# A change to a kernel

A Trainium2 kernel in Tile. Each change is traced through the code before it is run; then its result is given, and at the end why.

## The inputs

From the reference program:

~~~python
D_MODEL = 2048
BATCH = 1
SEQ = 256
DEPTH = 2
N_EVEN = (DEPTH + 1) // 2
N_ODD = DEPTH // 2
NORM_EPS = 1e-6
NEG_INF = -1e30
ROPE_THETA = 10000.0
D_FF = 4 * D_MODEL
NSA_HEADS = 8
NSA_KV_HEADS = 2
NSA_GROUP = NSA_HEADS // NSA_KV_HEADS
NSA_DH = 128
CMP_LEN = 32
CMP_STRIDE = 16
SLC_LEN = 64
SLC_TOPN = 16
WIN = 512
Q_BLOCK = 128
SLC_FORCE = 1e4
NSA_W = NSA_HEADS * NSA_DH
NSA_KV_W = NSA_KV_HEADS * NSA_DH
NSA_COLS = NSA_W + 6 * NSA_KV_W + 3 * NSA_HEADS
RW_HEADS = 16
RW_DH = 64
RW_W = RW_HEADS * RW_DH
RW_DECAY_LORA = 96
RW_A_LORA = 96
RW_G_LORA = 256
RW_LNX_EPS = 64e-5
RW_COLS = 3 * RW_W + RW_DECAY_LORA + RW_A_LORA + RW_G_LORA
LRU_W = 1024
LRU_BLOCKS = 8
LRU_BW = LRU_W // LRU_BLOCKS
CONV_W = 4
LRU_C = 8.0
HG_HEADS = 8
HG_DK = 128
HG_DV = 128
HG_KW = HG_HEADS * HG_DK
HG_VW = HG_HEADS * HG_DV
HG_CHUNK = 64
EVEN_COLS = NSA_COLS + RW_COLS
ODD_COLS = 2 * LRU_W + 2 * HG_KW + 2 * HG_VW
MIX_EVEN = NSA_W + RW_W
MIX_ODD = LRU_W + HG_VW
~~~

The reference program's inputs, by name, type and shape:

~~~text
x: float32 [1, 256, 2048]
norm_mix: float32 [2, 2048]
norm_mlp: float32 [2, 2048]
w_ff1: float32 [2, 2048, 8192]
w_ff2: float32 [2, 8192, 2048]
w_in_a: float32 [1, 2048, 6104]
w_out_a: float32 [1, 2048, 2048]
nsa_qk_gain: float32 [1, 4, 128]
nsa_cmp_w: float32 [1, 2, 32, 128, 128]
nsa_cmp_pe: float32 [1, 2, 32, 128]
rw_mu: float32 [1, 3520]
rw_w0: float32 [1, 1024]
rw_w2: float32 [1, 96, 1024]
rw_a0: float32 [1, 1024]
rw_a2: float32 [1, 96, 1024]
rw_g2: float32 [1, 256, 1024]
rw_k_k: float32 [1, 1024]
rw_k_a: float32 [1, 1024]
rw_r_k: float32 [1, 16, 64]
rw_lnx_w: float32 [1, 1024]
rw_lnx_b: float32 [1, 1024]
w_in_b: float32 [1, 2048, 6144]
w_out_b: float32 [1, 2048, 2048]
lru_conv_w: float32 [1, 4, 1024]
lru_conv_b: float32 [1, 1024]
lru_wa: float32 [1, 8, 128, 128]
lru_ba: float32 [1, 1024]
lru_wx: float32 [1, 8, 128, 128]
lru_bx: float32 [1, 1024]
lru_lambda: float32 [1, 1024]
hg_lb: float32 [2, 1024]
hg_norm: float32 [1, 1024]
~~~

## The kernel

This version passes the check below. Parts that the changes do not touch are left out, as marked.

~~~python
import math
from contextlib import ExitStack
import numpy as np
import concourse.bass as bass
import concourse.tile as tile
from concourse import mybir
from concourse._compat import with_exitstack
F32 = mybir.dt.float32
F32R = mybir.dt.float32r
U32 = mybir.dt.uint32
AF = mybir.ActivationFunctionType
ALU = mybir.AluOpType
AX = mybir.AxisListType
PSUM = bass.MemoryType.PSUM
DRAM = bass.MemoryType.DRAM
P = 128
T = 256
D = 2048
KT = D // P
NEG = -1.0e30
EPS = 1e-6
DECAY = -math.exp(-0.5)
SCALE = 128.0 ** -0.5
LN_EXP = "natural_log_exp_and_others"
_PAR = [
# ... lines 26 to 31 left out
_CON = [
# ... lines 33 to 36 left out
def _cols(spec):
    at, out = 0, {}
    for name, n in spec:
        out[name] = (at, at + n)
        at += n
    return out, at
PAR, NPAR = _cols(_PAR)
CON, NCON = _cols(_CON)
HG_LEVELS = (1, 2, 4, 8, 16, 32)
# ... lines 46 to 65 left out
):
    nc = tc.nc
    V, A, M, G = nc.vector, nc.scalar, nc.tensor, nc.gpsimd
    cst = ctx.enter_context(tc.tile_pool(name="cst", bufs=1))
    wraw = ctx.enter_context(tc.tile_pool(name="wraw", bufs=4))
    wspl = ctx.enter_context(tc.tile_pool(name="wspl", bufs=2))
    big = ctx.enter_context(tc.tile_pool(name="big", bufs=4))
    ev = ctx.enter_context(tc.tile_pool(name="ev", bufs=2))
    pmm = ctx.enter_context(tc.tile_pool(name="pmm", bufs=2, space=PSUM))
    pg = ctx.enter_context(tc.tile_pool(name="pg", bufs=2, space=PSUM))
    dram = ctx.enter_context(tc.tile_pool(name="dram", bufs=1, space=DRAM))
    par = cst.tile([P, NPAR], F32, name="par")
    con = cst.tile([P, NCON], F32, name="con")
    A.preload_act_table_set(LN_EXP)
    nc.scalar.dma_start(par, params)
    def p_(name, j=None, n=1):
        a, b = PAR[name]
        return par[:, a:b] if j is None else par[:, a + j : a + j + n]
    def c_(name):
        a, b = CON[name]
        return con[:, a:b]
    ident, bones, ones = c_("ident"), c_("bones"), c_("ones")
    epst = cst.tile([P, 4], F32, name="epst")
# ... lines 89 to 93 left out
    def bank(name, tag="ga"):
        return pg.tile([P, 512], F32, tag=tag, name=name)
    def half_of(pool, name):
        return pool.tile([P, 8, 512], F32R, tag="half", name=name)
    def operand(pool, name):
        return [t[:, k] for t in (half_of(pool, f"{name}_{h}") for h in range(2)) for k in range(8)]
    def load(src, h, name, pool=None):
        raw = (pool or wraw).tile([P, 8, P], F32, tag="raw", name=f"raw_{name}_{h}")
        nc.sync.dma_start(raw, src[:, h * 1024 : (h + 1) * 1024].rearrange("p (b c) -> p b c", c=P))
        return raw
    def split(raw, h, name):
        wh = wspl.tile([P, 8, P], F32R, tag="wh", name=f"wh_{name}_{h}")
        A.copy(wh, raw)
        wl = wspl.tile([P, 8, P], F32R, tag="wl", name=f"wl_{name}_{h}")
        V.tensor_sub(wl, raw, wh)
        return wh, wl
    def stream(src, name, pool=None):
        out = []
        for h in range(2):
            with tc.high_priority():
                out.append(split(load(src, h, name, pool if h else None), h, name))
        return out
    def behind():
        return tc.high_priority(-120)
    def mm3(ps, wh, wl, mv, first, last, folded=False):
        if folded:
            M.matmul(ps[:, :T], wh, mv[:, :T], start=first, stop=False)
            M.matmul(ps[:, :T], wh, mv[:, T:], start=False, stop=False)
        else:
            M.matmul(ps, wh, mv, start=first, stop=False)
        M.matmul(ps[:, :T], wl, mv[:, :T], start=False, stop=last)
    def narrow(name):
        ps = bank(f"nar_{name}")
        tc.keep_in_program_order(M.matmul(ps[:, 0:P], ident[0:64], ident[0:64], start=True, stop=True))
    def unit(src, mv, name, folded=False, tag=None, parts=None, pool=None, part_at=None):
        ps = bank(f"mm_{name}", tag) if tag else pmm.tile([P, 512], F32, tag="mm", name=f"mm_{name}")
        parts = parts or stream(src, name, pool)
        for k in range(KT):
            wh, wl = parts[k // 8]
            if k == part_at:
                M.matmul(ps, wh[:, k % 8], mv[k], start=False, stop=False)
                narrow(name)
                tc.keep_in_program_order(M.matmul(ps[:, :T], wl[:, k % 8], mv[k][:, :T], start=False, stop=False))
                continue
            mm3(ps, wh[:, k % 8], wl[:, k % 8], mv[k], k == 0, k == KT - 1, folded)
        return ps
    def evac(ps, name):
        t = ev.tile([P, T], F32, tag="t", name=f"t_{name}")
        s = ev.tile([P, T], F32, tag="s", name=f"s_{name}")
        with tc.high_priority():
            A.copy(t, ps[:, T:])
            V.tensor_add(s, ps[:, :T], t)
        return s
    def sigmoid(dst, src, bias=0.0):
        V.tensor_scalar(dst, src, bias, -80.0, op0=ALU.add, op1=ALU.max)
        A.activation(dst, dst, AF.Exp, scale=-1.0)
        A.activation(dst, dst, AF.Ln, bias=one_b[: dst.shape[0]])
        A.activation(dst, dst, AF.Exp, scale=-1.0)
    def act_set(name):
        return tc.keep_in_program_order(A.preload_act_table_set(name))
    def split_to(dst, src):
        A.copy(dst[:, :T], src)
        V.tensor_sub(dst[:, T:], src, dst[:, :T])
    def rsqrt_of(dst, src, scale, bias, name, pool):
        l = pool.tile([src.shape[0], src.shape[1]], F32, tag="rsl", name=f"l_{name}", bufs=2 if pool.name == "pn" else 1)
        A.activation(l, src, AF.Ln, bias=bias[: src.shape[0]], scale=scale)
        A.activation(dst, l, AF.Exp, scale=-0.5)
    def prepare(hx, j, x, gain):
        A.activation(hx[j][:, :T], x, AF.Copy, scale=p_(gain, j))
        V.scalar_tensor_tensor(hx[j][:, T:], x, p_(gain, j), hx[j][:, :T], ALU.mult, ALU.subtract)
    def square_sum(acc, j, x, name):
        if j == 0:
            A.activation(acc, x, AF.Square)
            return
        sq = ev.tile([P, T], F32, tag="sq", name=f"sq_{name}_{j}")
        A.activation(sq, x, AF.Square)
        V.tensor_add(acc, acc, sq)
    def rstd_of(acc, name):
        ps = bank(f"ms_{name}")
        M.matmul(ps[:, :T], ones, acc, start=True, stop=True)
        v = ev.tile([P, T], F32, tag="t", name=f"v_{name}")
        V.tensor_scalar(v, ps[:, :T], 1.0 / D, EPS, op0=ALU.mult, op1=ALU.add)
        r0 = ev.tile([P, T], F32, tag="s", name=f"r0_{name}")
        rsqrt_of(r0, v, 1.0, zero_b, name, ev)
        q = ev.tile([P, T], F32, tag="sq", name=f"q_{name}")
        V.tensor_mul(q, r0, r0)
        V.scalar_tensor_tensor(q, q, -0.5, v, ALU.mult, ALU.mult)
        r = ev.tile([P, T], F32, tag="rstd", name=f"rstd_{name}")
        V.scalar_tensor_tensor(r, q, 1.5, r0, ALU.add, ALU.mult)
        return r
    zer = cst.tile([P, 1], F32, name="zer")
    G.memset(zer, 0.0)
    zero_b = zer
    def norm(name):
        acc = ev.tile([P, T], F32, tag="acc", name=f"acc_{name}", bufs=1)
        hx = operand(big, f"hx_{name}")
        return acc, hx
    def touch(acc, hx, j, x, gain, name):
        prepare(hx, j, x, gain)
        square_sum(acc, j, x, name)
    def layer0_mix():
        with ExitStack() as st:
            mx = st.enter_context(tc.tile_pool(name="mx", bufs=1))
            acc, hx = norm("a0")
            rwp_d = dram.tile([P, 8, 4, 512], F32, name="rwp_d")
            pm_d = dram.tile([P, 8, 4, 2, P], F32, name="pm_d")
            wts = mx.tile([P, 8, 4], F32, name="wts", bufs=1)
            z_d = dram.tile([P, 32, 32], F32, name="z_d")
            gate = mx.tile([P, T], F32, name="gate", bufs=1)
            nb = mx.tile([P, 32, 32], F32, name="nb", bufs=1)
            yr = half_of(big, "yr")
            cw = big.tile([P, 4, 8, P], F32, tag="half", name="cw")
            def load_cw(w):
                nc.sync.dma_start(cw.rearrange("p b l e -> p b (l e)"), cmp_w[w].rearrange("b p n -> p b n"))
            with tc.tile_pool(name="pa", bufs=1) as pa:
                xi = [pa.tile([P, 8, T], F32, tag="rwp", name=f"xi_{i}", bufs=2) for i in range(2)]
                raws = []
                first = []
                with tc.high_priority(10**6):
# ... lines 213 to 219 left out
                    def squares(i):
                        sq = pa.tile([P, 4, T], F32, tag="pm", name=f"sq_a0_{i}", bufs=2)
                        A.activation(sq, xi[i // 2][:, 4 * (i % 2) : 4 * (i % 2) + 4], AF.Square)
                        V.tensor_add(sq[:, 0:2], sq[:, 0:2], sq[:, 2:4])
                        if i == 0:
                            V.tensor_add(acc, sq[:, 0], sq[:, 1])
                        else:
                            V.tensor_add(sq[:, 0], sq[:, 0], sq[:, 1])
                            V.tensor_add(acc, acc, sq[:, 0])
                    parts = []
                    for i in range(2):
# ... lines 231 to 236 left out
                    parts = [split(raws[2], 0, "i0_1")]
                    squares(1)
                    parts.append(split(raws[3], 1, "i0_1"))
                    first.append(unit(None, hx, "i0_1", parts=parts))
                    squares(2)
                    squares(3)
                    rstd = rstd_of(acc, "a0")
                first.append(unit(w_in0[2], hx, "i0_2", tag="ga"))
                first.append(unit(w_in0[3], hx, "i0_3", tag="gb"))
                rwkv_a(pa, gate, hx, scaled_by(rstd), rwp_d, pm_d, wts, nb, first, load_cw)
            with tc.tile_pool(name="pb", bufs=1) as pb, tc.tile_pool(name="pn", bufs=1) as pn:
                rw_solve(pb, nb, z_d)
                rwkv_b(pb, rwp_d, pm_d, z_d, wts, yr)
                kv = nsa_keys(pn, mx, hx, scaled_by(rstd), gate, cw, load_cw)
                yn = half_of(big, "yn")
                for j in range(8):
                    nsa_head(pn, mx, hx, scaled_by(rstd), kv, j, yn)
        return [t[:, k] for t in (yn, yr) for k in range(8)]
    def scaled_by(rstd, folded=False):
        def scaled(ps, out, name):
            if folded:
                with tc.high_priority():
                    V.tensor_mul(out, ps[:, :T], rstd)
            else:
                s = evac(ps, name)
                V.tensor_mul(out, s, rstd)
        return scaled
    def rwkv_a(pa, gate, hx, scaled, rwp_d, pm_d, wts, nb, first, load_cw):
        def tl(tag, shape=(P, T), bufs=1, name=None):
            return pa.tile(list(shape), F32, tag=tag, name=name or tag, bufs=bufs)
        def shifted(u, name, mu, out, rows=P):
            ub = tl("ub", (P, T + 1), 3, name=f"ub_{name}")
            G.memset(ub[:, 0:1], 0.0)
            scaled(first[u] if u < 4 else unit(w_in0[u], hx, f"i0_{u}"), ub[:, 1:], name)
            d = tl("d", bufs=2, name=f"d_{name}")
            V.tensor_sub(d[:rows], ub[:rows, 0:T], ub[:rows, 1:])
            V.scalar_tensor_tensor(out[:rows], d[:rows], p_("mu", mu)[:rows], ub[:rows, 1:], ALU.mult, ALU.add)
            return ub
        wl = tl("wl")
        ubw = shifted(0, "wl", 24, wl, 96)
        al = tl("al")
        shifted(1, "al", 25, al, 96)
        th = tl("th")
        sigmoid(gate[96:120], ubw[96:120, 1:])
        act_set("tanh_and_derivative")
        tc.keep_in_program_order(A.activation(th[:96], wl[:96], AF.Tanh))
        act_set(LN_EXP)
        sgl = tl("sgl", (P, 2, T))
        for i in range(2):
            gl = tl("gl", bufs=2, name=f"gl_{i}")
            shifted(2 + i, f"gl{i}", 26 + i, gl)
            sigmoid(sgl[:, i], gl)
        for j in range(8):
            if j == 4:
                load_cw(0)
            bk_ = lambda name: bank(name, ("ga", "gb", "gc")[j % 3])
            rwp = tl("rwp", (P, 4, 512), 2, name=f"rwp_{j}")
            ar = rwp[:, :, 0:128].rearrange("p c (w t) -> p c w t", w=2)
            pm = tl("pm", (P, 4, 2, P), 2, name=f"pm_{j}")
            js = slice(j * P, (j + 1) * P)
            w2j = tl("w2j", (P, P), 2, name=f"w2_{j}")
            nc.scalar.dma_start(w2j[:96], rw_w2[:, js])
            a2j = tl("a2j", (P, P), 2, name=f"a2_{j}")
            nc.scalar.dma_start(a2j[:96], rw_a2[:, js])
            ps = bk_(f"lora_{j}")
            M.matmul(ps[:, :T], w2j[:96], th[:96], start=True, stop=True)
            sg = tl("sg", bufs=2, name=f"sg_{j}")
            sigmoid(sg, ps[:, :T], bias=p_("w0", j))
            ps2 = bk_(f"lora2_{j}")
            M.matmul(ps2[:, :T], a2j[:96], al[:96], start=True, stop=True)
            aa = tl("aa", bufs=2, name=f"aa_{j}")
            sigmoid(aa, ps2[:, :T], bias=p_("a0", j))
            cs = tl("cs", bufs=2, name=f"cs_{j}")
            V.tensor_tensor_scan(cs, c_("reset"), sg, 0.0, ALU.mult, ALU.add)
            wi = tl("wi", name=f"wi_{j}")
            A.activation(wi, cs, AF.Exp, scale=-DECAY)
            w = tl("w", name=f"w_{j}")
            A.activation(w, cs, AF.Exp, scale=DECAY)
            wx = tl("wx", name=f"wx_{j}")
            V.tensor_sub(cs, cs, sg)
            A.activation(wx, cs, AF.Exp, scale=DECAY)
            A.copy(wts[:, j], w.rearrange("p (c t) -> p c t", c=4)[:, :, 63])
            r = tl("r", bufs=2, name=f"r_{j}")
            shifted(4 + 3 * j, f"r{j}", j, r)
            k = tl("k", bufs=2, name=f"k_{j}")
            shifted(5 + 3 * j, f"k{j}", 8 + j, k)
            vb = tl("vb", (P, 64 + T), 2, name=f"vb_{j}")
            G.memset(vb[:, 0:64], 0.0)
            v = vb[:, 64:]
            shifted(6 + 3 * j, f"v{j}", 16 + j, v)
            with behind():
                V.tensor_mul(ar[:, :, 1], r.rearrange("p (c t) -> p c t", c=4), w.rearrange("p (c t) -> p c t", c=4))
                sq = tl("tm", bufs=2, name=f"ksq_{j}")
                A.activation(sq, k, AF.Square, scale=p_("k_k", j))
                pss = bk_(f"kss_{j}")
                M.matmul(pss[:, :T], bones, sq, start=True, stop=True)
                ssm = tl("tm", bufs=2, name=f"ssm_{j}")
                V.tensor_scalar_max(ssm, pss[:, :T], 1e-24)
                rs = tl("rs", name=f"krs_{j}")
                rsqrt_of(rs, ssm, 1.0, zero_b, f"k{j}", pa)
                kkn = tl("kkn", name=f"kkn_{j}")
                V.scalar_tensor_tensor(kkn, k, p_("k_k", j), rs, ALU.mult, ALU.mult)
                V.scalar_tensor_tensor(
                    ar[:, :, 0], kkn.rearrange("p (c t) -> p c t", c=4), -1.0,
                    wx.rearrange("p (c t) -> p c t", c=4), ALU.mult, ALU.mult)
                bk = tl("bk", (P, 4, 2, 64), 2, name=f"bk_{j}")
                wi4 = wi.rearrange("p (c t) -> p c t", c=4)
                V.tensor_mul(kkn, kkn, aa)
                V.tensor_mul(bk[:, :, 0], kkn.rearrange("p (c t) -> p c t", c=4), wi4)
                kf = tl("kf", name=f"kf_{j}")
                V.tensor_scalar(kf, aa, 1.0, p_("k_a", j), op0=ALU.subtract, op1=ALU.mult)
                V.scalar_tensor_tensor(kf, kf, 1.0, k, ALU.add, ALU.mult)
                V.tensor_mul(bk[:, :, 1], kf.rearrange("p (c t) -> p c t", c=4), wi4)
                rk = tl("tm", bufs=2, name=f"rk_{j}")
                V.scalar_tensor_tensor(rk, r, p_("r_k", j), kf, ALU.mult, ALU.mult)
                psb = bk_(f"bon_{j}")
                M.matmul(psb[:, :T], bones, rk, start=True, stop=True)
                bv = tl("kf", name=f"bv_{j}")
                V.tensor_mul(bv, psb[:, :T], v)
                g2j = tl("g2j", (P, 2, P), 2, name=f"g2_{j}")
                nc.scalar.dma_start(g2j, rw_g2[:, :, j * P : (j + 1) * P])
                psg = bk_(f"gg_{j}")
                for i in range(2):
                    M.matmul(psg[:, :T], g2j[:, i], sgl[:, i], start=i == 0, stop=i == 1)
                pg4 = psg[:, :T].rearrange("p (c t) -> p c t", c=4)
                A.activation(rwp[:, :, 448:512], pg4, AF.Copy, scale=p_("lnx_w", j))
                V.scalar_tensor_tensor(
                    rwp[:, :, 384:448], bv.rearrange("p (c t) -> p c t", c=4), p_("lnx_b", j), pg4, ALU.add, ALU.mult)
                ptv = bk_(f"ptv_{j}")
                ptb = bk_(f"ptb_{j}")
                for c in range(4):
                    M.transpose(ptv[:, c * P : (c + 1) * P], vb[:, c * 64 : c * 64 + P], ident)
                    M.transpose(ptb[:, c * P : (c + 1) * P], bk[:, c], ident)
                A.copy(rwp[:, :, 256:384], ptv.rearrange("p (c t) -> p c t", c=4))
                A.copy(rwp[:, :, 128:256], ptb.rearrange("p (c t) -> p c t", c=4))
                pps = [bk_(f"pair_{j}_{q}") for q in range(2)]
                for c in range(4):
                    for q in range(2):
                        hs = slice(q * 64, q * 64 + 64)
                        M.matmul(pps[q][:, c * P : (c + 1) * P], bk[hs, c], ar[hs, c], start=True, stop=True)
                for q in range(2):
                    V.tensor_mul(
                        pm[:, :, q], pps[q].rearrange("p (s t) -> p s t", s=4),
                        c_("pair")[:, None, :].to_broadcast([P, 4, P]))
                G.dma_start(pm_d[:, j], pm)
                for i in range(2):
                    G.dma_start(
                        nb[i * 64 + j * 8 : i * 64 + j * 8 + 8],
                        pm_d[32 * i : 32 * i + 32, j, :, :, 32 * i : 32 * i + 32].rearrange("s c h t -> (c h) s t"))
                G.dma_start(rwp_d[:, j], rwp)
    def rw_solve(pb, nb, z_d):
        for s in range(1, 31):
            n = 31 - s
            tmp = pb.tile([P, 2, T], F32, tag="y", name=f"ztmp_{s}")
            tv = tmp.rearrange("p r t -> p (r t)")[:, : s * n].rearrange("p (r t) -> p r t", t=n)
            V.tensor_mul(
                tv, nb[:, 0:s, s : s + 1].to_broadcast([P, s, n]),
                nb[:, s : s + 1, s + 1 : 32].to_broadcast([P, s, n]))
            V.tensor_add(nb[:, 0:s, s + 1 : 32], nb[:, 0:s, s + 1 : 32], tv)
        G.memset(nb.rearrange("p r t -> p (r t)")[:, 0 : 1024 : 33], 1.0)
        G.dma_start(z_d, nb)
    def rwkv_b(pb, rwp_d, pm_d, z_d, wts, yr):
        def tl(tag, shape, bufs=1, name=None):
            return pb.tile(list(shape), F32, tag=tag, name=name or tag, bufs=bufs)
        inv_ = [tl(f"inv{i}", (P, 8, 64)) for i in range(2)]
        xv_ = [tl(f"xv{i}", (P, 4, P)) for i in range(2)]
        s_ = [tl(f"s{i}", (P, 4, P)) for i in range(2)]
        for t in inv_ + xv_ + s_:
            G.memset(t, 0.0)
        zv = z_d.rearrange("(i j c q) r t -> i c q r j t", i=2, j=8, c=4)
        for c, b in ((c, b) for c in range(4) for b in range(2)):
            inv, xv, s = inv_[b], xv_[b], s_[b]
            js = slice(4 * b, 4 * b + 4)
            n_ = f"{c}_{b}"
            tag = "gb" if b else "ga"
            inv8 = inv.rearrange("p (j q) t -> p j q t", q=2)
            for i in range(2):
                for q in range(2):
                    G.dma_start(inv8[32 * i : 32 * i + 32, :, q, 32 * i : 32 * i + 32], zv[i, c, q, :, js])
            pm = tl("pm", (P, 4, 2, P), 2, name=f"pmc_{n_}")
            G.dma_start(pm, pm_d[:, js, c])
            rw = tl("rw", (P, 4, 512), 2, name=f"rw_{n_}")
            G.dma_start(rw, rwp_d[:, js, c])
            G.memset(rw[0:64, :, 256:384], 0.0)
            pm8 = pm.rearrange("p j q t -> p (j q) t")
            zat = tl("zat", (64, 8, 32), name=f"zat_{n_}")
            V.transpose(zat[0:32], inv[0:32, :, 0:32])
            psh = bank(f"psh_{n_}", tag)
            for n in range(8):
                M.matmul(psh[32:64, n * 32 : (n + 1) * 32], pm8[0:32, n, 32:64], zat[0:32, n], start=True, stop=True)
            A.copy(zat[32:64].rearrange("p n t -> p (n t)"), psh[32:64, 0:256])
            psf = bank(f"psf_{n_}", tag)
            for n in range(8):
                M.matmul(psf[0:32, n * 32 : (n + 1) * 32], zat[32:64, n], inv[32:64, n, 32:64], start=True, stop=True)
            A.copy(inv[0:32, :, 32:64], psf[0:32, 0:256].rearrange("p (n t) -> p n t", n=8))
            ac, rc, uv = rw[:, :, 0:64], rw[:, :, 64:128], rw[:, :, 256:384]
            psx = bank(f"psx_{n_}", tag)
            for r in range(4):
                if c:
                    M.matmul(psx[0:64, r * P : (r + 1) * P], ac[:, r], s[:, r], start=True, stop=False)
                for h in range(2):
                    M.matmul(psx[0:64, r * P + h * 64 : r * P + h * 64 + 64], pm[:, r, h, 0:64],
                             uv[:, r, h * 64 : h * 64 + 64], start=c == 0, stop=c == 0 or h == 1)
            A.copy(xv[0:64].rearrange("p r t -> p (r t)"), psx[0:64])
            psu = bank(f"psu_{n_}", tag)
            for r in range(4):
                for h in range(2):
                    M.matmul(psu[0:64, r * P + h * 64 : r * P + h * 64 + 64], inv[:, 2 * r + h],
                             xv[:, r, h * 64 : h * 64 + 64], start=True, stop=True)
            A.copy(uv[0:64], psu[0:64].rearrange("p (r t) -> p r t", r=4))
            psy = bank(f"psy_{n_}", tag)
            for r in range(4):
                for h in range(2):
                    o = psy[h * 64 : h * 64 + 64, r * 64 : r * 64 + 64]
                    if c:
                        M.matmul(o, s[:, r, h * 64 : h * 64 + 64], rc[:, r], start=True, stop=False)
                    M.matmul(o, uv[:, r, h * 64 : h * 64 + 64], pm[:, r, h, 64:128], start=c == 0, stop=True)
            if c < 3:
                pss = bank(f"pss_{n_}", tag)
                for r in range(4):
                    for h in range(2):
                        M.matmul(pss[h * 64 : h * 64 + 64, r * 64 : r * 64 + 64],
                                 rw[:, r, 128 + h * 64 : 128 + h * 64 + 64], uv[:, r, h * 64 : h * 64 + 64], start=True, stop=True)
                for h in range(2):
                    hs = slice(h * 64, h * 64 + 64)
                    sd, pd = s[hs, :, h * 64 : h * 64 + 64], pss[hs, 0:T].rearrange("p (r t) -> p r t", r=4)
                    if c:
                        V.tensor_add(sd, sd, pd)
                    V.tensor_mul(sd, sd if c else pd, wts[hs, js, c : c + 1].to_broadcast([64, 4, 64]))
            y = tl("yc", (P, T), 2, name=f"y_{n_}")
            A.copy(y, psy[:, 0:T])
            pmn = bank(f"pmn_{n_}", tag)
            M.matmul(pmn[:, 0:T], bones, y, start=True, stop=True)
            V.scalar_tensor_tensor(y, pmn[:, 0:T], -1.0 / 64, y, ALU.mult, ALU.add)
            sq = tl("ysq", (P, T), name=f"ysq_{n_}")
            A.activation(sq, y, AF.Square)
            pvr = bank(f"pvr_{n_}", tag)
            M.matmul(pvr[:, 0:T], bones, sq, start=True, stop=True)
            rs = tl("ysq", (P, T), name=f"yrs_{n_}")
            rsqrt_of(rs, pvr[:, 0:T], 1.0 / 64, eps_ln, f"y{n_}", pb)
            V.tensor_mul(y, y, rs)
            y4 = y.rearrange("p (r t) -> p r t", r=4)
            V.tensor_mul(y4, y4, rw[:, :, 448:512])
            V.tensor_add(y4, y4, rw[:, :, 384:448])
            cs = slice(c * 64, c * 64 + 64)
            A.copy(yr[:, js, cs], y4)
            V.tensor_sub(yr[:, js, T + c * 64 : T + c * 64 + 64], y4, yr[:, js, cs])
    def norm_rope(u, gain, pool, out, cos, sin, tag, name):
        w = u.shape[1]
        def tl(tag):
            return pool.tile([P, w], F32, tag=tag, name=f"{tag}_{name}", bufs=2)
        sq = tl("nsq")
        A.activation(sq, u, AF.Square)
        ps = bank(f"nr_{name}", tag)
        M.matmul(ps[:, 0:w], ones, sq, start=True, stop=True)
        rs = tl("nrs")
        rsqrt_of(rs, ps[:, 0:w], 1.0 / 128, eps_n, name, pool)
        un = tl("nun")
        V.scalar_tensor_tensor(un, u, p_("qk_gain", gain), rs, ALU.mult, ALU.mult)
        V.tensor_mul(rs[64:128], un[0:64], sin[0:64])
        V.tensor_mul(rs[0:64], un[64:128], sin[64:128])
        V.tensor_mul(un, un, cos)
        if len(out.shape) == 3:
            un, rs = (t.rearrange("p (g n) -> p g n", g=out.shape[1]) for t in (un, rs))
        V.tensor_add(out, un, rs)
    def nsa_keys(pn, mx, hx, scaled, gate, cw, load_cw):
        def tl(tag, shape=(P, T), bufs=1, name=None):
            return pn.tile(list(shape), F32, tag=tag, name=name or tag, bufs=bufs)
        gt = tl("gt", (P, 2, 24))
        pgt = bank("gt", "gc")
        for i in range(2):
            M.transpose(pgt[:, 32 * i : 32 * i + 24], gate[96:120, i * P : (i + 1) * P], ident[96:120, 96:120])
        A.copy(gt, pgt[:, 0:64].rearrange("p (i n) -> p i n", i=2)[:, :, 0:24])
        kcat = tl("kcat", (P, 2, 528))
        vt = tl("vt", (P, 2, 2, 2, P))
        vc = tl("vc", (P, 2, P))
        G.memset(vc, 0.0)
        ptcs = [tl(f"ptc{i}") for i in range(2)]
        for ptc in ptcs:
            G.memset(ptc, 0.0)
        us = [mx.tile([P, 2, 16, 16], F32, tag="cmpu", name=f"cmpu_{w}", bufs=2) for w in range(2)]
        for w in range(2):
            for g in range(2):
                n = 28 + 2 * w + g
                scaled(unit(w_in0[n], hx, f"i0_{n}"), us[w][:, g].rearrange("p n l -> p (n l)"), f"cu{w}{g}")
        def compress(w):
            tag = "gc" if w else "gb"
            if w:
                load_cw(w)
            psc = bank(f"cmp_{w}", tag)
            for hf in range(2):
                up = tl("p", (P, 528), 4, name=f"upe_{w}_{hf}")[:, 0:512].rearrange("p (n l) -> p n l", l=16)
                if hf:
                    G.memset(up.rearrange("p (g n) l -> p g n l", g=2)[:, :, 15], 0.0)
                for g in range(2):
                    V.tensor_add(
                        up[:, 16 * g : 16 * g + 16 - hf], us[w][:, g, hf:],
                        p_("pe", w * 32 + hf * 16, 16)[:, None, :].to_broadcast([P, 16 - hf, 16]))
                for b in range(2):
                    for l in range(8):
                        cg = 32 * (l % 4)
                        M.matmul(psc[cg : cg + 32, 0:P], up[:, :, 8 * b + l], cw[:, 2 * hf + b, l],
                                 start=hf == 0 and b == 0 and l < 4, stop=hf == 1 and b == 1 and l >= 4)
            cc = tl("cc", (P, P), 1, name=f"cc_{w}")
            A.copy(cc, psc[:, 0:P])
            if w == 1:
                pv = bank("vcs", tag)
                for g in range(2):
                    M.matmul(pv[0:16, g * P : (g + 1) * P], c_("sum4")[:, 16 * g : 16 * g + 16], cc, start=True, stop=True)
                A.copy(vc[0:16], pv[0:16, 0:T].rearrange("p (g e) -> p g e", g=2))
            else:
                pt = bank("ckt", tag)
                M.matmul(pt[:, 0:32], cc, c_("sum4"), start=True, stop=True)
                norm_rope(pt[:, 0:32], 1, pn, kcat[:, :, 0:16], c_("cropec"), c_("cropes"), tag, "kc")
        for w in range(2):
            if w == 0:
                compress(0)
            for g in range(2):
                u = mx.tile([P, T], F32, tag="nu", bufs=3, name=f"ku_{w}_{g}")
                n = 32 + 4 * w + g
                scaled(unit(w_in0[n], hx, f"i0_{n}"), u, f"ku{w}{g}")
                norm_rope(u, 2 + w, pn, kcat[:, g, 16 + 256 * w : 272 + 256 * w], c_("ropec"), c_("ropes"), "gc" if g else "gb", f"k{w}{g}")
            if w == 0:
                compress(1)
            for g in range(2):
                u = mx.tile([P, T], F32, tag="nu", bufs=3, name=f"vu_{w}_{g}")
                n = 34 + 4 * w + g
                scaled(unit(w_in0[n], hx, f"i0_{n}"), u, f"vu{w}{g}")
                pt = bank(f"vtr_{w}_{g}", "gc" if g else "gb")
                for i in range(2):
                    M.transpose(pt[:, i * P : (i + 1) * P], u[:, i * P : (i + 1) * P], ident)
                A.copy(vt[:, w, g], pt[:, 0:256].rearrange("p (i d) -> p i d", i=2))
        return gt, kcat, vt, vc, ptcs
    def nsa_head(pn, mx, hx, scaled, kv, h, yn):
        gt, kcat, vt, vc, ptcs = kv
        g = h // 4
        tag = "gc" if h % 2 else "gb"
        def tl(tag, shape=(P, T), bufs=1, name=None):
            return pn.tile(list(shape), F32, tag=tag, name=f"{tag}_{h}" if name is None else name, bufs=bufs)
        u = mx.tile([P, T], F32, tag="nu", bufs=3, name=f"qu_{h}")
        scaled(unit(w_in0[40 + h], hx, f"i0_{40 + h}"), u, f"qu{h}")
        q = tl("q", bufs=2)
        norm_rope(u, 0, pn, q, c_("ropec"), c_("ropes"), tag, f"q{h}")
        ps0, ps1 = bank(f"s0_{h}", tag), bank(f"s1_{h}", tag)
        k = kcat[:, g]
        M.matmul(ps0[:, 0:144], q[:, 0:P], k[:, 0:144], start=True, stop=True)
        M.matmul(ps0[:, 144:272], q[:, 0:P], k[:, 272:400], start=True, stop=True)
        M.matmul(ps0[:, 272:288], q[:, P:T], k[:, 0:16], start=True, stop=True)
        M.matmul(ps1, q[:, P:T], k[:, 16:528], start=True, stop=True)
        sc = [(ps0[:, 0:16], ps0[:, 16:144], ps0[:, 144:272]), (ps0[:, 272:288], ps1[:, 0:256], ps1[:, 256:512])]
        zd = c_("zd")
        pts = tl("pts", (P, 2, 3, P), 2)
        ptc = ptcs[h % 2]
        pt0 = bank(f"t0_{h}", tag)
        pp = []
        for i in range(2):
            n = P * (i + 1)
            p = tl("p", (P, 528), 4, name=f"p_{h}_{i}")
            pp.append(p)
            m = tl("mxs", (P, 12), 4, name=f"mxs_{h}_{i}")
            mk = zd[:, 256 - n : 256]
            at = (p[:, 0:16], p[:, 16 : 16 + n], p[:, 16 + n : 16 + 2 * n])
            V.tensor_tensor_reduce(at[0], sc[i][0], c_("cadd")[:, 16 * i : 16 * i + 16], 1.0, NEG, ALU.add, ALU.max, m[:, 0:1])
            for b in (1, 2):
                V.tensor_tensor_reduce(at[b], sc[i][b], mk, 1.0, NEG, ALU.add, ALU.max, m[:, b : b + 1])
            V.tensor_scalar_sub(at[0], at[0], m[:, 0:1])
            V.tensor_scalar_mul(m[:, 4:6], m[:, 1:3], -SCALE)
            for b in range(3):
                A.activation(at[b], at[b], AF.Exp, bias=m[:, 3 + b : 4 + b] if b else 0.0, scale=SCALE,
                             accum_out=m[:, 6 + b : 7 + b])
            V.reciprocal(m[:, 9:12], m[:, 6:9])
            V.tensor_mul(m[:, 9:12], m[:, 9:12], gt[:, i].rearrange("p (b h) -> p b h", h=8)[:, :, h])
            V.scalar_tensor_tensor(at[0], at[0], m[:, 9:10], c_("cmul")[:, 16 * i : 16 * i + 16], ALU.mult, ALU.mult)
            for b in (1, 2):
                V.tensor_scalar_mul(at[b], at[b], m[:, 9 + b : 10 + b])
            M.transpose(pt0[0:80, i * P : (i + 1) * P], p[:, 0:80], ident)
            if i == 0:
                for b in range(2):
                    M.transpose(pt0[:, (2 + b) * P : (3 + b) * P], at[1 + b], ident)
                A.copy(pts[:, :, 0], pt0[:, T:].rearrange("p (b t) -> p b t", b=2))
        A.copy(ptc[0:16], pt0[0:16, 0:T])
        pt1 = bank(f"t1_{h}", tag)
        for b in range(4):
            M.transpose(pt1[:, b * P : (b + 1) * P], pp[1][:, 16 + b * P : 16 + (b + 1) * P], ident)
        A.copy(pts[:, :, 1:3], pt1.rearrange("p (b m t) -> p b m t", b=2, m=2))
        po = bank(f"o_{h}", tag)
        for b in range(2):
            M.matmul(po[:, 0:T], vt[:, b, g, 0], pts[:, b, 0:2], start=b == 0, stop=False)
            M.matmul(po[:, P:T], vt[:, b, g, 1], pts[:, b, 2], start=False, stop=False)
        M.matmul(po[:, 0:T], vc[:, g], ptc, start=False, stop=True)
        split_to(yn[:, h], po[:, 0:T])
    def layer1_mix(hx, rstd, ym):
        scaled = scaled_by(rstd)
        with ExitStack() as st:
            hp = st.enter_context(tc.tile_pool(name="hp", bufs=1))
            hgmk = hp.tile([P, 7, P], F32, name="hgmk")
            nc.scalar.dma_start(hgmk, hgmask)
            lw = hp.tile([P, 2, 8, P], F32, name="lw")
            nc.scalar.dma_start(lw, lru_w)
            prm = hp.tile([P, 8, 8], F32, name="prm")
            mxl, e0, e1 = prm[:, 0], prm[:, 1], prm[:, 2]
            V.tensor_max(mxl, p_("lb0"), p_("lb1"))
            V.tensor_sub(e0, p_("lb0"), mxl)
            V.tensor_sub(e1, p_("lb1"), mxl)
            A.activation(prm[:, 1:3], prm[:, 1:3], AF.Exp)
            V.tensor_add(mxl, e0, e1)
            V.reciprocal(mxl, mxl)
            V.tensor_mul(e0, e0, mxl)
            V.tensor_mul(e1, e1, mxl)
            V.tensor_add(e1, e0, e1)
            lower, oml = prm[:, 1], prm[:, 2]
            V.tensor_sub(lower, e1, e0)
            V.tensor_scalar(oml, lower, -1.0, 1.0, op0=ALU.mult, op1=ALU.add)
            sp = prm[:, 3]
            ab = prm[:, 4]
            V.tensor_scalar(ab, p_("lam"), -1.0, None, op0=ALU.mult)
            V.tensor_tensor(sp, ab, p_("lam"), ALU.min)
            A.activation(sp, sp, AF.Exp)
# ... lines 655 to 667 left out
            at = [hp.tile([P, 384], F32, name=f"at{i}") for i in range(2)]
# ... lines 669 to 674 left out
    def hgrn_head(hp, h, hx, scaled, ym, hgmk, prm, at):
        gt = ("ga", "gb", "gc")[h % 3]
        def bk_(name):
            return bank(name, gt)
        def tl(tag, shape=(P, T), bufs=1, name=None):
            return hp.tile(list(shape), F32, tag=tag, name=name, bufs=bufs)
# ... lines 681 to 700 left out
        with behind():
# ... lines 702 to 704 left out
            iv = tl("iv", bufs=2, name=f"iv_{h}")
            A.copy(iv, pt[:, 0:T])
            a = at[h % 2]
            for b in range(4):
# ... lines 709 to 711 left out
                for x, m in enumerate(todo):
                    if m == 0:
                        for i in range(2):
                            ii = slice(i * P, (i + 1) * P)
                            M.matmul(pl[:, x * T + i * P : x * T + (i + 1) * P], k[:, ii], q[:, ii], start=True, stop=True)
                    else:
                        e = tl("he", bufs=2, name=f"he_{h}_{m}")
                        nb = T // (2 * m)
# ... lines 720 to 750 left out
            for i in range(2):
                M.matmul(ph[0:64, i * 64 : i * 64 + 64], ks[:, i * P : i * P + 64], qs[:, i * P + 64 : (i + 1) * P], start=True, stop=True)
            A.copy(a[0:64].rearrange("p (i t) -> p i t", t=P)[:, 0:3:2, 64:128],
                   ph[0:64, 0:128].rearrange("p (i t) -> p i t", i=2))
            ph2 = bk_(f"hh2_{h}")
            V.tensor_scalar_mul(qs[:, 192:256], qs[:, 192:256], tot[:, 2:3])
            V.tensor_scalar_mul(ks[:, 0:64], ks[:, 0:64], tot[:, 1:2])
            M.matmul(ph2[:, 0:P], ks[:, 0:P], qs[:, P:T], start=True, stop=True)
            A.copy(a[:, P:T], ph2[:, 0:P])
            po = bk_(f"ho_{h}")
            M.matmul(po[:, 0:T], iv[:, 0:P], a[:, 0:T], start=True, stop=False)
            M.matmul(po[:, P:T], iv[:, P:T], a[:, T : T + P], start=False, stop=True)
            sq = tl("hsq", name=f"hsq_{h}")
            A.activation(sq, po[:, 0:T], AF.Square)
            pss = bk_(f"hss_{h}")
            M.matmul(pss[:, 0:T], ones, sq, start=True, stop=True)
            rs = tl("hsq", name=f"hrs_{h}")
            rsqrt_of(rs, pss[:, 0:T], 1.0 / 128, eps_n, f"h{h}", hp)
            V.tensor_mul(g, g, rs)
            y = tl("hy", name=f"hy_{h}")
            V.scalar_tensor_tensor(y, po[:, 0:T], p_("hg_norm", h), g, ALU.mult, ALU.mult)
            split_to(ym[8 + h], y)
    def lru_group(hp, grp, hx, scaled, ym, lw, prm):
        def tl(tag, shape=(P, T), bufs=4, name=None):
            return hp.tile(list(shape), F32, tag=tag, name=name, bufs=bufs)
        js = range(4 * grp, 4 * grp + 4)
        xc, rr, ii, tt, gate = {}, {}, {}, {}, {}
        for j in js:
# ... lines 779 to 781 left out
            with behind():
# ... lines 783 to 786 left out
                for w in range(2):
                    ps = bank(f"lru_{j}_{w}", "gb" if w else "ga")
                    M.matmul(ps[:, 0:T], lw[:, w, j], x, start=True, stop=True)
                    o = tl("lr" if w == 0 else "li", name=f"lri_{j}_{w}")
                    A.activation(o, ps[:, 0:T], AF.Identity, bias=p_("ba" if w == 0 else "bx", j))
                    (rr if w == 0 else ii)[j] = o
            gate[j] = tl("lgt", name=f"lgt_{j}")
            scaled(unit(w_in1[33 + 2 * j], hx, f"i1_{33 + 2 * j}"), gate[j], f"lgt{j}")
# ... lines 795 to 822 left out
    def out_proj(xs, w_out, ym, order, acc, hx, gain, name):
        for o, half in enumerate(order):
            for c2 in range(8):
                parts = stream(w_out[half, c2], f"{name}_{half}_{c2}")
                for x in range(2):
                    c = 2 * c2 + x
                    ps = pmm.tile([P, 512], F32, tag="mm", name=f"mm_{name}_{half}_{c}")
# ... lines 830 to 832 left out
                    if o == 0:
                        s = evac(ps, f"{name}_{half}_{c}")
                        V.tensor_add(xs[:, c], xs[:, c], s)
                    else:
                        with tc.high_priority():
                            V.tensor_add(xs[:, c], xs[:, c], ps[:, :T])
                        touch(acc, hx, c, xs[:, c], gain, name)
    def mlp(layer, xs, hx, rstd, nxt, zp, zraw):
        z = {}
        def up(q):
            zq = z[q] = operand(big if q % 2 == 0 else zp, f"z_{layer}_{q}")
            for k in range(KT):
                n = f"f1_{layer}_{q}_{k}"
                s = evac(unit(w_ff1[layer, q * KT + k], hx, n, pool=zraw, part_at=4 if q == 0 and k == 1 else None), n)
                V.tensor_mul(s, s, rstd)
                V.scalar_tensor_tensor(s, s, 0.0, s, ALU.max, ALU.mult)
                split_to(zq[k], s)
        def down(q):
            for c in range(KT):
                n = f"f2_{layer}_{q}_{c}"
                s = evac(unit(w_ff2[layer, q, c], z[q], n, pool=zraw), n)
                V.tensor_add(xs[:, c], xs[:, c], s)
                if q == 3:
                    nxt(c)
# ... lines 857 to 865 left out
    xpool = ctx.enter_context(tc.tile_pool(name="xpool", bufs=1))
    xs = xpool.tile([P, KT, T], F32, name="xs")
# ... lines 868 to 872 left out
    with tc.tile_pool(name="zp0", bufs=2) as zp, tc.tile_pool(name="zraw0", bufs=4) as zraw:
        nacc = []
        def next0(c):
            if c == 0:
                nacc.extend(norm("a1"))
            touch(nacc[0], nacc[1], c, xs[:, c], "gmix1", "a1")
# ... lines 879 to 886 left out
    with tc.tile_pool(name="zp1", bufs=2) as zp, tc.tile_pool(name="zraw1", bufs=4) as zraw:
        mlp(1, xs, hx, rstd, lambda c: nc.sync.dma_start(outT[:, c], xs[:, c]), zp, zraw)
def _chunks(w):
    k, n = w.shape
    return np.ascontiguousarray(w.reshape(k // P, P, n // P, P).transpose(2, 1, 0, 3)).reshape(n // P, P, k)
def _vec(v):
    return np.asarray(v).reshape(-1, P).T
def _padded(w):
    return np.concatenate([w, np.zeros((w.shape[0], P - w.shape[1]), w.dtype)], axis=1)
def _layout(i):
# ... lines 897 to 901 left out
    nsa, rw = w[:, :2584], w[:, 2584:]
# ... lines 903 to 917 left out
    def outp(w):
        return np.ascontiguousarray(
            w.reshape(2, 8, P, 8, 2, P).transpose(0, 3, 2, 4, 1, 5)).reshape(2, 8, P, D)
# ... lines 921 to 925 left out
    def put(name, m):
        s, e = PAR[name]
        assert m.shape == (P, e - s), (name, m.shape)
        par[:, s:e] = m
# ... lines 930 to 944 left out
    def cput(name, m):
        s, e = CON[name]
        con[: m.shape[0], s:e] = m
# ... lines 948 to 953 left out
    def rope(pos):
        inv = (f32(10000.0) ** (-(np.arange(0, 128, 2, dtype=f32) / f32(128)))).astype(f32)
        ang = pos.astype(f32)[:, None] * inv[None, :]
        return np.cos(ang).astype(f32), np.sin(ang).astype(f32)
# ... lines 958 to 970 left out
    cput("cropec", np.tile(c.T, (2, 2)))
    cput("cropes", np.tile(np.concatenate([s.T, -s.T]), (1, 2)))
# ... lines 973 to 976 left out
        same = ar[:, None] // (2 * m) == ar[None, :] // (2 * m)
# ... lines 978 to 986 left out
_INS = ["xT", "w_in0", "w_in1", "w_out0", "w_out1", "w_ff1", "w_ff2", "params", "consts", "hgmask",
        "rw_w2", "rw_a2", "rw_g2", "cmp_w", "lru_w"]
def kernel(**inputs):
# ... lines 990 to 994 left out
    for name in _INS:
        arr = np.ascontiguousarray(laid[name])
        arrays[f"in_{name}_dram"] = arr
        args.append(nc.dram_tensor(f"in_{name}_dram", arr.shape, mybir.dt.from_np(arr.dtype), kind="ExternalInput").ap())
    args.append(nc.dram_tensor("out_0_dram", (P, KT, T), F32, kind="ExternalOutput").ap())
# ... lines 1000 to 1005 left out
~~~

## The check

Each version is built for the chip and then run in the instruction-level simulator with its race detector on. The run must end, and the outputs must be finite and agree with the reference within bounds. A version can fail by a data race, a semaphore race, a deadlock, NaN or inf, wrong values, a read of memory that it has not written, or a refusal by the build. The simulator fills memory that was never written with NaN and refuses most reads of bytes that still belong to an earlier tile. Tile gives a tile its slot at its first write; tiles of one tag take their slots in the order in which the code first writes them, while other ready work may be reordered; a deadlock over slots is found when the kernel is built. The race detector takes semaphore waits and drains, with what follows from them, as order. Queue order serves between TensorE's matmuls and transposes, except in the row-tile case below; on another engine it does not order a compute instruction's write after an earlier compute instruction's read, whatever the distance. It also counts as data races, when nothing orders them, two engines on one PSUM bank and 32-partition quadrant, reads included; two matmuls from different row tiles of one tiling mode into one bank and quadrant; and two Pool instructions in which different Q7 cores both read or both write the same 16 partitions, the cores being counted from each operand's start partition. A wait on an engine's compute instruction covers its earlier compute instructions. Most reads of SBUF or PSUM bytes last written under another tensor's name are refused, padding included.

## Change 1, to the kernel above

~~~diff
--- before.py
+++ after.py
@@ -404,11 +404,10 @@
         for t in inv_ + xv_ + s_:
             G.memset(t, 0.0)
         zv = z_d.rearrange("(i j c q) r t -> i c q r j t", i=2, j=8, c=4)
-        for c, b in ((c, b) for c in range(4) for b in range(2)):
+        def chunk(c, b):
             inv, xv, s = inv_[b], xv_[b], s_[b]
             js = slice(4 * b, 4 * b + 4)
             n_ = f"{c}_{b}"
-            tag = "gb" if b else "ga"
             inv8 = inv.rearrange("p (j q) t -> p j q t", q=2)
             for i in range(2):
                 for q in range(2):
@@ -421,16 +420,18 @@
             pm8 = pm.rearrange("p j q t -> p (j q) t")
             zat = tl("zat", (64, 8, 32), name=f"zat_{n_}")
             V.transpose(zat[0:32], inv[0:32, :, 0:32])
-            psh = bank(f"psh_{n_}", tag)
+            psh = bank(f"psh_{n_}")
             for n in range(8):
                 M.matmul(psh[32:64, n * 32 : (n + 1) * 32], pm8[0:32, n, 32:64], zat[0:32, n], start=True, stop=True)
             A.copy(zat[32:64].rearrange("p n t -> p (n t)"), psh[32:64, 0:256])
-            psf = bank(f"psf_{n_}", tag)
+            yield
+            psf = bank(f"psf_{n_}")
             for n in range(8):
                 M.matmul(psf[0:32, n * 32 : (n + 1) * 32], zat[32:64, n], inv[32:64, n, 32:64], start=True, stop=True)
             A.copy(inv[0:32, :, 32:64], psf[0:32, 0:256].rearrange("p (n t) -> p n t", n=8))
             ac, rc, uv = rw[:, :, 0:64], rw[:, :, 64:128], rw[:, :, 256:384]
-            psx = bank(f"psx_{n_}", tag)
+            yield
+            psx = bank(f"psx_{n_}")
             for r in range(4):
                 if c:
                     M.matmul(psx[0:64, r * P : (r + 1) * P], ac[:, r], s[:, r], start=True, stop=False)
@@ -438,13 +439,15 @@
                     M.matmul(psx[0:64, r * P + h * 64 : r * P + h * 64 + 64], pm[:, r, h, 0:64],
                              uv[:, r, h * 64 : h * 64 + 64], start=c == 0, stop=c == 0 or h == 1)
             A.copy(xv[0:64].rearrange("p r t -> p (r t)"), psx[0:64])
-            psu = bank(f"psu_{n_}", tag)
+            yield
+            psu = bank(f"psu_{n_}")
             for r in range(4):
                 for h in range(2):
                     M.matmul(psu[0:64, r * P + h * 64 : r * P + h * 64 + 64], inv[:, 2 * r + h],
                              xv[:, r, h * 64 : h * 64 + 64], start=True, stop=True)
             A.copy(uv[0:64], psu[0:64].rearrange("p (r t) -> p r t", r=4))
-            psy = bank(f"psy_{n_}", tag)
+            yield
+            psy = bank(f"psy_{n_}")
             for r in range(4):
                 for h in range(2):
                     o = psy[h * 64 : h * 64 + 64, r * 64 : r * 64 + 64]
@@ -452,7 +455,8 @@
                         M.matmul(o, s[:, r, h * 64 : h * 64 + 64], rc[:, r], start=True, stop=False)
                     M.matmul(o, uv[:, r, h * 64 : h * 64 + 64], pm[:, r, h, 64:128], start=c == 0, stop=True)
             if c < 3:
-                pss = bank(f"pss_{n_}", tag)
+                yield
+                pss = bank(f"pss_{n_}")
                 for r in range(4):
                     for h in range(2):
                         M.matmul(pss[h * 64 : h * 64 + 64, r * 64 : r * 64 + 64],
@@ -465,12 +469,14 @@
                     V.tensor_mul(sd, sd if c else pd, wts[hs, js, c : c + 1].to_broadcast([64, 4, 64]))
             y = tl("yc", (P, T), 2, name=f"y_{n_}")
             A.copy(y, psy[:, 0:T])
-            pmn = bank(f"pmn_{n_}", tag)
+            yield
+            pmn = bank(f"pmn_{n_}")
             M.matmul(pmn[:, 0:T], bones, y, start=True, stop=True)
             V.scalar_tensor_tensor(y, pmn[:, 0:T], -1.0 / 64, y, ALU.mult, ALU.add)
             sq = tl("ysq", (P, T), name=f"ysq_{n_}")
             A.activation(sq, y, AF.Square)
-            pvr = bank(f"pvr_{n_}", tag)
+            yield
+            pvr = bank(f"pvr_{n_}")
             M.matmul(pvr[:, 0:T], bones, sq, start=True, stop=True)
             rs = tl("ysq", (P, T), name=f"yrs_{n_}")
             rsqrt_of(rs, pvr[:, 0:T], 1.0 / 64, eps_ln, f"y{n_}", pb)
@@ -481,6 +487,10 @@
             cs = slice(c * 64, c * 64 + 64)
             A.copy(yr[:, js, cs], y4)
             V.tensor_sub(yr[:, js, T + c * 64 : T + c * 64 + 64], y4, yr[:, js, cs])
+        for c in range(4):
+            halves = [chunk(c, b) for b in range(2)]
+            while halves:
+                halves = [h for h in halves if next(h, 1) is None]
     def norm_rope(u, gain, pool, out, cos, sin, tag, name):
         w = u.shape[1]
         def tl(tag):
~~~

### Trace

1. The diff, hunk by hunk, all inside `rwkv_b`.
- Hunk 1: the loop body becomes the generator `chunk(c, b)`; the `tag` line ("gb" or "ga") is removed.
- Hunk 2: `psh`, `psf`, `psx` take the default tag "ga" of pool `pg` (bufs=2); yields come before `psf` and `psx`. SBUF tag `zat` (pool `pb`, bufs 1) now spans a yield.
- Hunk 3: `psu`, `psy` go to "ga", with a yield before each.
- Hunk 4: `pss` goes to "ga", with a yield before it when `c < 3`.
- Hunk 5: `pmn`, `pvr` go to "ga", with yields before them; tags `yc` (bufs 2) and `ysq` (bufs 1) span yields.
- Hunk 6: a driver advances `chunk(c, 0)` and `chunk(c, 1)` in turn until both end.

2. The driver. `next(h, 1) is None` keeps a half that yielded and drops one that ended. Both halves share `c`, so they yield equally often: 7 times for c = 0, 1, 2 and 6 times for c = 3. The segments are S1 (loads, `zat`, `psh`), S2 (`psf`), S3 (`psx`), S4 (`psu`), S5 (`psy`), S6 (`pss`, state update, `y` copy), S7 (`pmn`, `sq`), S8 (`pvr`, `rs`, output). The code order is S1(0), S1(1), S2(0), S2(1) and so on. For c = 3 the `y` copy falls into S5. Every instruction of the old loop is still traced once.

3. Operands and data. No shape, engine or index changes. `inv_[b]`, `xv_[b]`, `s_[b]` are separate tiles per half, and `s_[b]` is still updated in order of c, since the `while` loop ends before the next c. The halves write `yr[:, 0:4]` and `yr[:, 4:8]`. PSUM space is unchanged: "ga", "gb", "gc" and "mm" at 2 banks each make 8, and "gb" stays in use in `rwkv_a`. The arithmetic is the same as before.

4. Tags `pm` and `rw`, two slots each. S1(0) takes one slot and S1(1) the other. At c = 1, `pmc_1_0` needs a slot from c = 0: `pm` is last read in S5 and `rw` in S8, both traced earlier. Two live tiles fit two slots.

5. Tag `zat`, one slot: `tl("zat", (64, 8, 32), name=f"zat_{n_}")` with the default `bufs=1`. Does the second tile wait on a reader that waits on it? For c = 0:
- S1(0): `V.transpose(zat[0:32], ...)` is the first write of `zat_0_0` and takes the slot. `psh_0_0` takes "ga" slot A and is released after `A.copy(zat[32:64]..., psh[32:64, 0:256])`.
- S1(1): the transpose into `zat_0_1` needs the slot. `zat_0_0` is last read by `M.matmul(psf[0:32, ...], zat[32:64, n], inv[32:64, n, 32:64], ...)`, which now lies in S2(0).
- The matmuls into `psh_0_1` read `zat[0:32, n]` of `zat_0_1`, so the first write of `psh_0_1` waits for that transpose.
- S2(0): `psf_0_0` has tag "ga" as well, and the code writes it after `psh_0_1`.

6. Can reordering open this? A free bank exists, because "ga" has two slots and `psh_0_0` has been released. Tile may reorder ready work, but tiles of one tag are first written in the order the code writes them. The "ga" order is `psh_0_0`, `psh_0_1`, `psf_0_0`. The chain is: first write of `psf_0_0` follows first write of `psh_0_1`; that matmul reads `zat_0_1`; `zat_0_1` gets its slot only on the release of `zat_0_0`; that release follows the eight matmuls into `psf_0_0`. With the old tags, `psh_0_1` was in "gb" and all of half 0 came first in the code. Here the removal of `tag` and the yield before `psf` together put all four links in place. The cycle is closed at c = 0 and holds on every schedule; it repeats at c = 1, 2 and 3.

7. Tag "ga" around `psy`, for c = 0. `psy_0_0` (S5(0)) and `psy_0_1` (S5(1)) are first written in that order and take both slots. S6(0) starts with `pss = bank(f"pss_{n_}")`, which needs a slot. The only reader of `psy_0_0` is `A.copy(y, psy[:, 0:T])`, traced after the `pss` work in S6(0). That copy writes `y_0_0` in tag `yc`, where it is the first tile, and reads nothing from `pss`. It is ready work of another tag, so it may move ahead, release `psy_0_0` and let `pss_0_0` in. `y_0_1` has the second `yc` slot and frees `psy_0_1` likewise. This place resolves by reordering alone and is no cycle.

8. Tag `ysq`, one slot. The write order is `ysq_0_0` (S7(0)), `ysq_0_1` (S7(1)), `yrs_0_0` (S8(0)), `yrs_0_1`.
- `ysq_0_0` is released after `M.matmul(pvr[:, 0:T], bones, sq, ...)` into `pvr_0_0`. In "ga" that follows `pmn_0_1`, which reads only `y_0_1` and does not need `ysq`. `pmn_0_0` is released after its `scalar_tensor_tensor`, so a bank is free.
- `ysq_0_1` then takes the slot and is released by the matmul into `pvr_0_1`, which follows `pvr_0_0` in "ga". `pmn_0_1` is released by then, so it gets the second bank while `pvr_0_0` is still held.
- `yrs_0_0` then takes the slot. The `Ln` activation that reads `pvr_0_0` writes tag `rsl`, one slot in `pb`, whose order `l_y0_0`, `l_y0_1` is served in turn.
This chain is tight but runs through.

9. PSUM conflicts between halves. Each `bank()` tile is 512 fp32 columns, one whole bank, and two live tiles hold different slots, so the halves never share a bank while both are live. The Trainium skill, on the page "PSUM — Partial Sum Buffer", says that a first matmul clears the written-bits only in the bank that holds its output; the groups of the other half are therefore untouched. `psh` is written from operand rows 0:32 and `psf` from rows 32:64, two row tiles; a slot passes from one to the other only after the `A.copy` that reads the earlier tile, which itself waits on those matmuls.

10. The callers in `layer0_mix` that matter, `rw_solve(pb, nb, z_d)` and `rwkv_b(pb, ...)`, are printed; its left-out lines are not relied on.

11. Weighing. Steps 3, 4, 7, 8 and 9 close. Step 6 leaves a cycle over slots between the single `zat` slot and the write order of tag "ga", present from the first chunk pair and independent of timing. Such a cycle is found when the kernel is built, before any race or value check could be reached. The forecast is a deadlock.

Verdict before the run: it deadlocks (chance of passing: 4 in 100).

### Result

The version deadlocked.

~~~text
DeadlockException: Deadlock detected!
Tile pmc_1_0_2804 (needed by I-2805, InstDMACopy from kernel.py::416) is waiting for a slot of tag 'pm' of pool 'pb' (bufs=2); all of that tag's slots are held by pmc_0_0_2626, pmc_0_1_2647.
Tile rw_1_0_2806 (needed by I-2807, InstDMACopy from kernel.py::418) is waiting for a slot of tag 'rw' of pool 'pb' (bufs=2); all of that tag's slots are held by rw_0_0_2628, rw_0_1_2649.
Tile zat_0_1_2652 (needed by I-2653, InstStreamTranspose from kernel.py::422) is waiting for a slot of tag 'zat' of pool 'pb' (bufs=1); all of that tag's slots are held by zat_0_0_2631.
Tile nr_q4_4743 (needed by I-4744, InstMatmult from kernel.py::501) is waiting for a slot of tag 'gb' of pool 'pg' (bufs=2); all of that tag's slots are held by o_0_4309, o_2_4557.
Tile nsq_q6_4989 (needed by I-4990, InstActivation from kernel.py::499) is waiting for a slot of tag 'nsq' of pool 'pn' (bufs=2); all of that tag's slots are held by nsq_q4_4741, nsq_q5_4865.
Tile nr_q5_4867 (needed by I-4868, InstMatmult from kernel.py::501) is waiting for a slot of tag 'gc' of pool 'pg' (bufs=2); all of that tag's slots are held by o_1_4433, o_3_4681.
Tile wh_o0_1_1_0_5257 (needed by I-5258, InstTensorCopy from kernel.py::106) is waiting for a slot of tag 'wh' of pool 'wspl' (bufs=2); all of that tag's slots are held by wh_o0_1_0_0_5201, wh_o0_1_0_1_5207.
Tile qu_7_5061 (needed by I-5111, InstTensorTensor from kernel.py::262) is waiting for a slot of tag 'nu' of pool 'mx' (bufs=3); all of that tag's slots are held by qu_4_4689, qu_5_4813, qu_6_4937.
Tile raw_o0_1_3_0_5367 (needed by I-5368, InstDMACopy from kernel.py::102) is waiting for a slot of tag 'raw' of pool 'wraw' (bufs=4); all of that tag's slots are held by raw_o0_1_1_0_5255, raw_o0_1_1_1_5261, raw_o0_1_2_0_5311, raw_o0_1_2_1_5317.
If the tiles on a line above must be live at the same time, raise bufs= for their tag or give some of them another tag.
  line 1010, in kernel: with tile.TileContext(nc) as tc:
~~~

## Trying a fix

Step 6 found it: `zat_0_1` waits for the one `zat` slot held by `zat_0_0`, whose `psf_0_0` reads follow `psh_0_1` in "ga". The `pmc_1_0` and `rw_1_0` lines follow from it. Both halves need a live `zat`, so the tag needs two slots.

~~~diff
--- before.py
+++ after.py
@@ -419,5 +419,5 @@
             G.memset(rw[0:64, :, 256:384], 0.0)
             pm8 = pm.rearrange("p j q t -> p (j q) t")
-            zat = tl("zat", (64, 8, 32), name=f"zat_{n_}")
+            zat = tl("zat", (64, 8, 32), 2, name=f"zat_{n_}")
             V.transpose(zat[0:32], inv[0:32, :, 0:32])
             psh = bank(f"psh_{n_}")
~~~

With two slots `zat_0_1` is written while `zat_0_0` lives, so `psh_0_1` and then `psf_0_0` proceed; `zat_1_0` waits only on finished `psf_0_0` matmuls. The "ga", `yc`, `ysq` and `rsl` orders close as steps 7 and 8 say. The new cost is 8 * 32 * 4 = 1024 bytes per partition beside `pn`, `mx` and `big`. The printed tiles leave a few KiB, but `_PAR` and `_CON` are not fully printed, so space is the main risk. Chance of passing: 88 in 100.

The patched version passed the check.

The pass confirms that a second `zat` slot opens the cycle, that 1024 bytes more per partition fit, and that "ga", `yc`, `ysq` and `rsl` close as traced; the patched version was not run on a chip. The doubt over space rested on the left-out `_PAR` and `_CON` lines. The patch cures the fault, adds no order and keeps every yield; it gives up only that space. No other printed tag needs mending. That the tag "needs" two slots is too strict: with half 1 left on "gb", `psf_0_0` would not have to follow `psh_0_1`, and this cycle would be open with one `zat` slot too, though the halves would then take turns on that slot.

## Why change 1 failed

The deciding rule is Tile's, as the check states it: a slot is given at first write, and tiles of one tag are first written in code order. Before the change the same one-slot `zat` line was safe, because all of half 0 preceded half 1 in the code, and half 1 used "gb"; either alone spared `psf_0_0` from following `psh_0_1`. The later lines are likely consequences: `yn` is a fifth "half" tile in `big` (bufs=4), first written after `yr`, whose first write the stuck chunk never reaches.

On a chip. The build stops while the instructions are being ordered, so no program exists and nothing reaches a chip.

The trace in hindsight. The forecast of a deadlock was right, and by the right cause: steps 5 and 6 decided it, and they hold. The yield counts of step 2 recount to 7 and 6, and the banks of step 3 to 8. Step 6's repeat at c = 1 to 3 was not reached, since the build stopped at c = 0. Step 7 closed `psy` by reordering and step 8 closed `ysq` by following its slots in turn; the patched version leaves both places as the change wrote them and passes, so the run bears out those closures. No step rested on left-out lines.

To carry over. When two copies of a loop body are interleaved with yields, list each tag with fewer slots than the copies have tiles of it that live across a yield. Then check whether a use that must end before a slot is released waits, directly or through the write order of a shared tag, on an instruction that itself needs that slot.
